# A change to a kernel

A Trainium2 kernel in raw Bass. Each change is traced through the code before it is run; then its result is given, and at the end why.

## The inputs

From the reference program:

~~~python
D_MODEL = 1024
BATCH = 1
SEQ = 256
DEPTH = 2
CONV_CH = D_MODEL // 4
CONV_WIDTH = 31
MOBA_HEADS = 4
MOBA_HEAD_DIM = D_MODEL // 16
MOBA_WIDTH = MOBA_HEADS * MOBA_HEAD_DIM
MOBA_BLOCK = 256
MOBA_TOPK = 3
MOBA_Q_CHUNK = 64
GLA_HEADS = 4
GLA_WIDTH = D_MODEL // 2
GLA_DV = GLA_WIDTH // GLA_HEADS
GLA_DK = GLA_DV // 2
GLA_GATE_RANK = 16
GLA_TAU = 16.0
GLA_CHUNK = 32
MIX_WIDTH = CONV_CH + MOBA_WIDTH + GLA_WIDTH
D_FF = 2816
FFN_CONV_WIDTH = 3
NORM_EPS = 1e-6
NEG_INF = -1e30
COL_A = 2 * CONV_CH
COL_B = 3 * MOBA_WIDTH
COL_C_Q = GLA_HEADS * GLA_DK
COL_C_K = GLA_HEADS * GLA_DK
COL_C_V = GLA_WIDTH
COL_C_G = GLA_GATE_RANK
COL_C_R = GLA_WIDTH
COL_C = COL_C_Q + COL_C_K + COL_C_V + COL_C_G + COL_C_R
IN_COLS = COL_A + COL_B + COL_C
CTX_LEN = 256
GRID_W = 64
HEAD_DIM = 64
N_HEADS = D_MODEL // HEAD_DIM
NA_HEADS = N_HEADS // 2
WA_HEADS = N_HEADS - NA_HEADS
WA_KV_HEADS = max(1, WA_HEADS // 4)
NA_KH = 8
NA_KW = 16
WA_WINDOW = 128
WA_BLOCK = 128
N_MOD = 9
def setup_inputs(seed=0):
    out = dict(first_inputs(seed))
    for name, value in second_inputs(seed + 1).items():
        if name != "x":
            out[name + "_2"] = value
    return out
def setup_inputs(seed=0):
    import zlib
    import numpy as np
    out = dict(_drawn_inputs(seed))
    spreads = {}
    factors = {'conv_b': 2.856,
     'conv_ln_b': 5.712,
     'ffn_conv_b': 2.914,
     'b_ada_2': 2.778,
     'norm_g_2': 8.0,
     'qk_norm_g_2': 8.0,
     'na_rpb_2': 8.0,
     'wa_sink_2': 8.0}
    for name, (base, spread) in spreads.items():
        noise = np.random.default_rng([zlib.crc32(name.encode()), seed]).standard_normal(out[name].shape)
        drawn = base * np.exp(spread * noise) if base else spread * noise
        out[name] = __import__('jax').numpy.asarray(drawn.astype(out[name].dtype))
    for name, factor in factors.items():
        out[name] = (out[name] * factor).astype(out[name].dtype)
    return out
~~~

## The kernel

This version passes the check below. Parts that the changes do not touch are left out, as marked.

~~~python
from contextlib import ExitStack
import numpy as np
import concourse.bass as bass
from concourse import mybir
F32 = mybir.dt.float32
F32R = mybir.dt.float32r
BF16 = mybir.dt.bfloat16
I32 = mybir.dt.int32
ALU = mybir.AluOpType
ACT = mybir.ActivationFunctionType
AX = mybir.AxisListType
P = 128
D = 1024
KT = D // P
SEQ = 256
# ... lines 16 to 22 left out
CHUNK = 32
# ... lines 24 to 34 left out
EPS = 1e-6
# ... lines 36 to 39 left out
_par = {}
# ... lines 41 to 43 left out
    _par[name] = _n
# ... lines 45 to 62 left out
_col("final_g", 8)
N_PAR = _n
# ... lines 65 to 74 left out
        self.l, self.blk, self.m0, self.pairs, self.ffn = l, blk, m0, pairs, ffn
def make_plan():
    blocks = []
    total = dict(u=0)
    def add(kind, units, **kw):
        blocks.append(Block(kind, units, total["u"], **kw))
        total["u"] += units
    def ffn(l, blk, groups, which=0):
        for a, b in groups:
            add("up", 4 * (b - a), l=l, blk=blk, m0=a, pairs=b - a, ffn=which)
            add("down", 2 * (b - a), l=l, blk=blk, m0=a, pairs=b - a, ffn=which)
    whole = ((0, PAIRS),)
    for l in range(DEPTH):
        add("in1", 23, l=l)
        add("out", 8, l=l, blk=1)
        ffn(l, 1, whole)
    for l in range(DEPTH):
        ffn(l, 2, GROUPS, 0)
        add("in2", 18, l=l)
        add("out", 8, l=l, blk=2)
# ... lines 95 to 97 left out
def first_unit(kind, l, blk=0):
    return next(b.u for b in PLAN if b.kind == kind and b.l == l and b.blk == blk)
def up_unit(l, blk, ffn, m, q):
    b = next(b for b in PLAN if b.kind == "up" and (b.l, b.blk, b.ffn) == (l, blk, ffn) and b.m0 <= m < b.m0 + b.pairs)
    return b.u + 4 * (m - b.m0) + q
def down_unit(l, blk, ffn, half, j):
    b = next(b for b in PLAN if b.kind == "down" and (b.l, b.blk, b.ffn) == (l, blk, ffn)
             and b.m0 <= j < b.m0 + b.pairs)
    return b.u + half * b.pairs + j - b.m0
# ... lines 107 to 117 stand in the diff
        self.sq = count["sq"]
        self.rs = count["rs"]
        self.sc = count["sc"]
        self.hr = count["hr"]
        self.pair = count["pair"]
        self.grp = count["grp"]
        self.qk = count["qk"]
        self.nm = count["nm"]
class Old:
    def __init__(self, s, ring, tok, gate):
        self.s, self.ring, self.tok, self.gate = s, ring, tok, gate
G = None
MIX1_UNITS = [0, 1, 2, 3, 10, 11, 12, G, 13, 14, 15, 16, 17, 18, G, 4, 5, G, 6, 7, 8, G, 9, G, 19, G, 20, G, 21, G, 22]
OUT_UNITS = [0, 2, 4, 6, 1, 3, 5, 7]
MIX1_OUT = [1, G, 3, G, 5, G, 7, G, G, 0, 2, 4, 6]
# ... lines 133 to 135 left out
def make_streams():
    count = {s: dict(tok=0, v=0, upd=0, sq=0, rs=0, sc=0, hr=0, pair=0, grp=0, qk=0, nm=0) for s in "AB"}
    stages = dict(A=[], B=[])
    mode = dict(A=None, B=None)
    def add(s, kind, steps, solo, more, **kw):
        c = count[s]
        mixing = kind == "mix1" or (kind == "norm" and kw["blk"] == 1 and kw["which"] == 0)
        ring = 4 if solo and not mixing else 2
        st = Stage(s, kind, steps, c, solo, ring, mode[s] is not None and mode[s] != ring, **kw)
        mode[s] = ring
        stages[s].append(st)
        c["v"] += sum(u is not None for u in steps)
        for name, n in more.items():
# ... lines 149 to 156 stand in the diff
            steps += [up_unit(l, blk, which, m, q) for m in range(a, b) for q in range(4)]
            steps += [down_unit(l, blk, which, half, j) for half in range(2) for j in range(a, b)]
        tok = count[s]["tok"] + PAIRS + 2 * len(GROUPS) - 1
        add(s, "ffn", steps, solo, dict(tok=PAIRS + 2 * len(GROUPS), pair=PAIRS), l=l, blk=blk, ffn=which)
        return Old(s, 4 if solo else 2, tok, None if blk == 1 else (l, 2 * which))
    def mix1(l):
        u0 = first_unit("in1", l)
        o0 = first_unit("out", l, 1)
        steps = [G if u is G else u0 + u for u in MIX1_UNITS]
        steps += [G] * 6
        steps += [G if u is G else o0 + u for u in MIX1_OUT]
        tok = count["A"]["tok"] + 9
        add("A", "mix1", steps, True, dict(tok=10, sq=3, rs=3, hr=4, grp=4), l=l)
        return Old("A", 2, tok, None)
    def in2(s, l, solo, kv_only, late=False):
# ... lines 172 to 174 left out
        if kv_only:
            steps = ka + [va[0], G, va[1], G, va[2], va[3]] + [kv[0], kv[1], G, G]
        else:
            steps = qa + [ka[0], G, ka[1], G, ka[2], ka[3]] + [va[0], G, va[1], G, va[2], va[3]] + kv
            steps += [qb[0], G, qb[1], G, qb[2], qb[3]] + ([] if late else [G, G])
        n = 2 if kv_only else 4
        return add(s, "in2", steps, solo, dict(tok=5 if kv_only else 9 - late, qk=n, rs=n), l=l, kv_only=kv_only,
                   late=late)
    def att2(s, l, solo, proj):
        add(s, "att2", [G] * (19 if solo else 3 * 18), solo, dict(tok=16 + proj.late, grp=16), l=l, proj=proj)
    def out2(s, l, solo):
        o = first_unit("out", l, 2)
        add(s, "out2", [o + u for u in OUT_UNITS], solo, dict(tok=2), l=l)
        return Old(s, 4 if solo else 2, count[s]["tok"] - 1, (l, 1))
    old = None
    for l in range(DEPTH):
# ... lines 191 to 197 stand in the diff
            last = l == DEPTH - 1
            if s == "B" and last:
                norm(s, False, 2, 0, l, old)
                old = ffn(s, False, l, 2, 0)
                norm(s, False, 2, 1, l, old)
                in2(s, l, False, True)
                continue
            norm(s, False, 2, 0, l, old)
            old = ffn(s, False, l, 2, 0)
            norm(s, False, 2, 1, l, old)
            att2(s, l, last, in2(s, l, False, False, last))
            old = out2(s, l, last)
            norm(s, last, 2, 2, l, old)
            old = ffn(s, last, l, 2, 1)
        if s == "A":
            add("A", "end", [G], True, dict(upd=1), old=old)
    return stages, count
STAGES, COUNT = make_streams()
class Visit:
    def __init__(self, s, stage, i, unit):
        self.s, self.stage, self.i, self.unit = s, stage, i, unit
        self.g, self.final, self.ada = None, False, 0
def make_order():
    todo = {s: [Visit(s, st, i, u) for st in STAGES[s] for i, u in enumerate(st.steps)] for s in "AB"}
    joint = next(i for i, v in enumerate(todo["A"]) if not v.stage.solo)
# ... lines 223 to 240 left out
    def a_may():
        return ia < len(a) and (a[ia].unit is None or len(open_units) <= (LAG if a[ia].unit in shared else 0)) \
            and not (a[ia].stage.solo and ib < len(b)) \
# ... lines 244 to 264 left out
    for v in order:
# ... lines 266 to 271 left out
        v.final = v.s == "B" or v.unit not in shared
# ... lines 273 to 276 left out
def place_ada():
    t = 0
    for v in ORDER:
        st = v.stage
        if v.unit is None or not v.final or t >= ADA_UNITS:
# ... lines 282 to 291 left out
        if st.kind == "ffn" and st.blk == 1 and st.l == DEPTH - 1 and left == 1:
            assert t == 3 * KT, t
    assert t == ADA_UNITS, t
place_ada()
def visits_until():
    n = dict(A=0, B=0)
    out = {}
    for v in ORDER:
        if v.unit is not None:
            n[v.s] += 1
            if v.final:
# ... lines 303 to 306 left out
    def __init__(self, i, tok, q, keys, v, scale=1.0, causal=None, bias=None, window=None, sink=None, si=0, yi=0,
                 out=None, dst=None):
        self.i, self.tok, self.q, self.keys, self.v, self.scale = i, tok, q, keys, v, scale
# ... lines 310 to 312 left out
class Counter:
    def __init__(self):
        self.steps = 0
        self.mm = None
def bcast_last(ap, n):
    return ap.unsqueeze(2).to_broadcast([ap.shape[0], ap.shape[1], n])
def bcast_mid(ap, n):
    return ap.unsqueeze(1).to_broadcast([ap.shape[0], n, ap.shape[1]])
def flat(ap):
    return ap.rearrange("p a b -> p (a b)")
# ... lines 323 to 328 stand in the diff
        self.par_in = new("par_in")
        self.mask_in = new("mask_in")
        self.cond_in = new("cond_in")
        self.cond_ready = new("cond_ready")
        self.stored = new("stored")
        self.at_zero = new("at_zero")
        self.expo_ready = new("expo_ready")
# ... lines 336 to 370 left out
class StreamSemaphores:
    def __init__(self, new, s):
        self.done = new("done" + s)
        self.evac = new("evac" + s)
        self.upd = new("upd" + s)
        self.fin = new("fin" + s)
        self.squared = new("squared" + s)
        self.summed = new("summed" + s)
        self.stats = new("stats" + s)
        self.var = new("var" + s)
        self.r0 = new("r0" + s)
        self.rstd = new("rstd" + s)
        self.spread = new("spread" + s)
# ... lines 384 to 409 left out
FIRST_JOINT = next(i for i, st in enumerate(STAGES["A"]) if not st.solo)
KV_FIRST = [st.tok + 5 for st in STAGES["B"] if st.kind == "in2"]
KV_READY = [st.tok + (5 if st.kv_only else 8) for st in STAGES["B"] if st.kind == "in2"]
def build_kernel(nc, xT, ctxT, wstream, adastream, par, const, imask, cond, outT):
    with ExitStack() as ctx:
# ... lines 415 to 428 left out
        SC = at("SC", 178 * K + 256, [P, 2, D])
        small = [186 * K + 256]
        def sb(name, shape, dt=F32):
            t = at(name, small[0], shape, dt)
            small[0] += (4 * int(np.prod(shape[1:])) + 31) // 32 * 32
            return t
        PAR = sb("PAR", [P, N_PAR])
        CON = sb("CON", [P, N_CONST])
        MASKI = sb("MASKI", [P, P], I32)
        MOD = sb("MOD", [P, DEPTH, MODS, 2])
        GAIN = sb("GAIN", [P, DEPTH, 3, KT, 2])
# ... lines 440 to 445 stand in the diff
        AA, AB = 72 * K + 192, 124 * K + 192
        for s, h_at, x_at, arena in ((A, 40 * K + 192, 150 * K + 256, AA), (B, 56 * K + 192, 158 * K + 256, AB)):
            n = s.name
            s.sem = StreamSemaphores(lambda name: ctx.enter_context(nc.semaphore(name)), n)
            s.X = at("X" + n, x_at, [P, KT, SEQ])
            s.H_hi = at("H_hi" + n, h_at, [P, KT, SEQ], F32R)
            s.H_lo = at("H_lo" + n, h_at + 8 * K, [P, KT, SEQ], F32R)
            s.TMP = at("TMP" + n, h_at + 8 * K, [P, KT, SEQ])
# ... lines 454 to 460 left out
            s.V_ = sb("V_" + n, [P, 16])
            s.T_ = sb("T_" + n, [P, 16])
            s.R0 = sb("R0" + n, [P, 16])
            s.RS = sb("RS" + n, [P, 16])
            s.G_ = sb("G_" + n, [P, 2])
            s.NM = sb("NM" + n, [P, 2, 2])
            s.SM = sb("SM" + n, [P, 2, 2])
            s.RI = sb("RI" + n, [P, 2, 2])
            s.ES = sb("ES" + n, [P, 2, 2])
        A.SQ = [at("SQA0", AA + 30 * K, [P, 4, SEQ]), at("SQA1", AA + 34 * K, [P, 4, SEQ])]
        B.SQ = [at("SQB0", AB + 20 * K, [P, 4, SEQ]), at("SQB1", AB, [P, 4, SEQ])]
        A.SG = at("SGA", AA + 28 * K, [P, 2 * SEQ])
        B.SG = at("SGB", AB + 24 * K, [P, 2 * SEQ])
        U = at("U", AA + 24 * K, [P, 4, SEQ])
        A.PR = at("PRA", AA + 18 * K, [P, 2, 2, 512])
        A.PTS = at("PTSA", AA + 26 * K, [P, 2, 2, 512])
        B.PR = at("PRB", AB + 18 * K, [P, 2, 2, SEQ])
        B.PTS = at("PTSB", AB + 22 * K, [P, 2, 2, SEQ])
        ROT = at("ROT", AA + 34 * K, [P, 4, SEQ])
# ... lines 480 to 487 left out
        QKG = at("QKG", AA + 16 * K, [P, 4, SEQ])
        KD = at("KD", AA + 20 * K, [P, 2, SEQ])
# ... lines 490 to 496 left out
        ST = at("ST", AA + 30 * K, [P, NCH, 2, P])
# ... lines 498 to 503 left out
        AC = at("AC", AA + 49 * K, [P, 2, SEQ])
# ... lines 505 to 508 left out
        def ps(st, tok):
            if st.ring == 4:
                return slots[tok % 4]
            return slots[tok % 2 + (2 if st.s == "B" else 0)]
# ... lines 513 to 525 left out
        def par1(name, i=0, rows=slice(0, P)):
            o = _par[name] + i
            return PAR[rows, o:o + 1]
# ... lines 529 to 579 left out
        def _(sp):
            half = KT // 2
            sp.dma_start(A.X[:, 0:half, :], xT[:, 0:half, :]).then_inc(S.x_in, 16)
            sp.dma_start(A.X[:, half:KT, :], xT[:, half:KT, :]).then_inc(S.x_in, 16)
            sp.dma_start(CON[:, 0:CON_HEAD], const[:, 0:CON_HEAD]).then_inc(S.head_in, 16)
            sp.dma_start(PAR[:, 0:PAR_HEAD], par[:, 0:PAR_HEAD]).then_inc(S.head_in, 16)
# ... lines 586 to 598 left out
            sp.dma_start(PAR[:, PAR_HEAD:], par[:, PAR_HEAD:]).then_inc(S.par_in, 16)
# ... lines 600 to 603 left out
            sp.dma_start(B.X[:, :, :], ctxT).then_inc(S.ctx_in, 16)
# ... lines 605 to 617 left out
            sp.wait_ge(A.sem.evac, st.old.tok)
            sp.dma_start(outT[:, 0:half, :], A.X[:, 0:half, :]).then_inc(S.stored, 16)
            sp.wait_ge(A.sem.upd, st.upd + 1)
            sp.dma_start(outT[:, half:half + 2, :], A.X[:, half:half + 2, :]).then_inc(S.stored, 16)
            sp.wait_ge(A.sem.evac, st.old.tok + 1)
            sp.dma_start(outT[:, half + 2:KT, :], A.X[:, half + 2:KT, :]).then_inc(S.stored, 16)
            sp.wait_ge(S.stored, 48)
        @block.gpsimd
        def _(pool):
            def root(s, rs, n):
                pool.wait_ge(s.sem.var, rs + 1)
                pool.tensor_tensor(s.R0[:, 0:n], s.V_[:, 0:n], EXPO[:, 0:n], ALU.pow).then_inc(s.sem.r0, 1)
# ... lines 630 to 640 left out
            def norm(s, st):
# ... lines 642 to 646 left out
            def final(s, st):
# ... lines 648 to 699 left out
        def _(pe):
            now = Counter()
            def open_token(s, st, tok):
                n = st.ring
                need = tok - n + 1
                if st.fresh and tok < st.tok + n:
                    need = max(need, st.tok)
                    if s is A and st.solo and st.blk == 2:
                        pe.wait_ge(B.sem.evac, COUNT["B"]["tok"])
                if s is B and tok < n:
                    pe.wait_ge(A.sem.evac, STAGES["A"][FIRST_JOINT].tok)
                wait(pe, s.sem.evac, need)
# ... lines 712 to 721 left out
            def feat(s, st, tok, q, h_need=None, lead=0):
                wl, wh = weights()
                b = blocks(st, tok)
                for t in range(2):
                    for k in range(4):
# ... lines 727 to 730 left out
                        mm = three(b[:, 2 * (q // 2) + t, :], wl[:, c], wh[:, c], s.H_lo[:, kt, :], s.H_hi[:, kt, :],
                                   kt == 4 * lead and t == 0, kt == 7 - 4 * lead)
                mm.then_inc(s.sem.done, 1)
            def token(s, st, tok, q):
                wl, wh = weights()
                o = 256 * (q // 2)
                for tt in range(2):
                    out = ps(st, tok)[:, tt, o:o + 256]
                    tk = slice(P * tt, P * tt + P)
                    for k in range(4):
                        kt = 4 * (q % 2) + k
                        c = slice(256 * k, 256 * k + 256)
                        pe.matmul(out, s.H_lo[:, kt, tk], wh[:, c], start=q == 0 and k == 0, stop=False,
                                  skip_group_check=True)
                        pe.matmul(out, s.H_hi[:, kt, tk], wl[:, c], start=False, stop=False, skip_group_check=True)
                        mm = pe.matmul(out, s.H_hi[:, kt, tk], wh[:, c], start=False, stop=kt == KT - 1,
                                       skip_group_check=True)
                mm.then_inc(s.sem.done, 1)
            def stats(s, p, cols, rhs, width):
                for c, tiles in enumerate(cols):
                    for i, b in enumerate(tiles):
                        mm = pe.matmul(p[:, 0, width * c:width * c + width], b, rhs, start=c == 0 and i == 0,
                                       stop=i == len(tiles) - 1, skip_group_check=True)
                mm.then_inc(s.sem.stats, 1)
            def spread(s, rs, outs):
                pe.wait_ge(s.sem.rstd, rs + 1)
                for out, src, rep in outs:
                    if rep == P:
                        mm = pe.transpose(out, src.to_broadcast([P, P]), ident)
                    for h in range(2 if rep == 64 else 0):
                        mm = pe.matmul(out[64 * h:64 * h + 64], src[:, h:h + 1].to_broadcast([P, 64]), ident,
                                       start=True, stop=True, skip_group_check=True)
                mm.then_inc(s.sem.spread, 1)
            def norm_sums(s, st):
                open_token(s, st, st.tok)
                p = ps(st, st.tok)
                for i, kt in enumerate((0, 4, 6)):
                    pe.wait_ge(s.sem.summed, 3 * st.nm + i + 1)
                    for tt in range(2):
                        mm = pe.matmul(p[:, 0, tt:tt + 1], s.SQ[kt // 4][:, kt % 4, P * tt:P * tt + P],
                                       con("ones", 1), start=i == 0 and tt == 0, stop=i == 2, skip_group_check=True)
                mm.then_inc(s.sem.stats, 1)
            def norm_spread(s, st):
# ... lines 774 to 787 stand in the diff
                yield
            def ffn(s, st):
                tok, pair = st.tok, st.pair
                first = True
                for a, b in GROUPS:
                    for m in range(a, b):
                        open_token(s, st, tok)
                        for q in range(4):
                            feat(s, st, tok, q, (lambda kt: st.hr - 8 + kt + 1) if first and q < 2 else None)
# ... lines 797 to 799 left out
                    for half in range(2):
                        open_token(s, st, tok)
                        out = blocks(st, tok)
                        for j in range(a, b):
                            wl, wh = weights()
                            pe.wait_ge(s.sem.hid_ready, pair + j + 1)
                            for k in range(2):
                                for t in range(4):
                                    c = slice(512 * k + P * t, 512 * k + P * t + P)
                                    x = slice(SEQ * k, SEQ * k + SEQ)
                                    mm = three(out[:, t, :], wl[:, c], wh[:, c], s.HID[:, j - a, 1, x],
                                               s.HID[:, j - a, 0, x], j == a and k == 0 and t % 2 == 0,
                                               j == b - 1 and k == 1)
                            mm.then_inc(s.sem.done, 1)
                            yield
                        tok += 1
            def out_units(s, st, tok, qs, h_need):
                for i in qs:
                    q = OUT_UNITS[i]
                    if q in (0, 4):
                        open_token(s, st, tok + q // 4)
                    feat(s, st, tok + q // 4, q % 4, h_need)
                    yield
            def scores(s, st, g):
                if st.kind == "mix1":
                    open_glue(g.tok)
                else:
                    open_token(s, st, g.tok)
                p = group_ps(st, g)
                for n, k in enumerate(g.keys):
                    for h in range(2):
                        b = slice(64 * h, 64 * h + 64)
                        mm = pe.matmul(p[:, h, SEQ * n:SEQ * n + SEQ], g.q[b], k[b], start=True, stop=True,
                                       skip_group_check=True)
                mm.then_inc(s.sem.scores, 1)
            def probs_t(s, st, g):
                pe.wait_ge(s.sem.probs, g.i + 1)
                p, pr = group_ps(st, g), buffers(s, st)[0]
                for h in range(2):
                    for kb in range(g.nk // P):
                        mm = pe.transpose(p[:, h, P * kb:P * kb + P], pr[:, g.i % 2, h, P * kb:P * kb + P], ident)
                mm.then_inc(s.sem.probsT, 1)
            def weighted(s, st, g):
# ... lines 843 to 845 left out
                for kb in range(n):
                    for h in range(2):
                        mm = pe.matmul(p[64 * h:64 * h + 64, 0, 0:P], g.v(h, kb), pts[:, g.i % 2, h, P * kb:P * kb + P],
                                       start=kb == 0, stop=kb == n - 1, skip_group_check=True)
                mm.then_inc(s.sem.pv, 1)
            def mix1(s, st):
# ... lines 852 to 860 left out
                for kt in range(KT):
                    c = slice(P * kt, P * kt + P)
                    mm = three(ps(st, tok + 1)[:, 0, 0:SEQ], wl[:, c], wh[:, c], s.H_lo[:, kt, :], s.H_hi[:, kt, :],
                               kt == 0, kt == KT - 1)
                mm.then_inc(s.sem.done, 1)
                yield
                open_token(s, st, tok + 2)
                for q in range(4):
                    feat(s, st, tok + 2, q)
                    yield
                    if q == 1:
                        open_glue(n0)
                        pe.wait_ge(s.sem.evac, tok + 2)
                        for t in range(2):
                            o = _par[f"gate_w{l}"] + P * t
                            mm = pe.matmul(glue(n0)[:, 0, SEQ * t:SEQ * t + SEQ], PAR[0:16, o:o + P],
                                           GG[0:16, :], start=True, stop=True, skip_group_check=True)
                        mm.then_inc(S.gate_logits, 1)
# ... lines 879 to 885 left out
                for tt in range(2):
                    for t in range(2):
                        o = SEQ * tt + P * t
                        mm = pe.transpose(glue(n0 + 1)[:, 0, o:o + P], KD[:, t, P * tt:P * tt + P], ident)
                mm.then_inc(S.kdT, 1)
                open_glue(n0 + 2)
                for tt in range(2):
                    for pair in range(2):
                        for par_ in range(2):
# ... lines 895 to 897 left out
                            mm = pe.matmul(glue(n0 + 2)[:, par_, c:c + P], QKG[b, 2 + pair, tk], QKG[b, pair, tk],
                                           start=True, stop=True, skip_group_check=True)
                mm.then_inc(S.attnT, 1)
                yield
                open_token(s, st, tok + 4)
                for q in range(4):
                    feat(s, st, tok + 4, q)
                    yield
                    if q == 1:
                        pe.wait_ge(s.sem.evac, tok + 4)
                        pe.wait_ge(S.glue, n0 + 2)
                        for i in range(2):
                            open_glue(n0 + 3 + i)
                            for c0, h in ((x, y) for x in (2 * i, 4 + 2 * i) for y in range(4)):
                                for c in range(c0, min(c0 + 2, NCH - 1)):
                                    r = slice(CHUNK * (c % 4), CHUNK * (c % 4) + CHUNK)
                                    o = (c // 4) * 256 + (h // 2) * 128
                                    mm = pe.matmul(glue(n0 + 3 + i)[64 * (h % 2):64 * (h % 2) + 64, c % 2, o:o + P],
                                                   KDT[r, c // 4, 64 * h:64 * h + 64], VG[r, c // 4, P * h:P * h + P],
                                                   start=True, stop=True, skip_group_check=True)
                            mm.then_inc(S.d_state, 1)
                        yield
                open_token(s, st, tok + 5)
                for q in range(2):
                    token(s, st, tok + 5, q)
                    yield
                    if q == 0:
# ... lines 925 to 928 left out
                        for tt, pair in ((x, y) for x in range(2) for y in range(2)):
                            o = pair * SEQ + tt * P
                            for h in range(2):
                                pe.matmul(out[:, h, o:o + P], VG[:, tt, 256 * pair + P * h:256 * pair + P * h + P],
                                          AT[:, 4 * h + 2 * tt + pair, :], start=True, stop=False,
                                          skip_group_check=True)
                            for c in range(max(4 * tt, 1), 4 * tt + 4):
                                o2 = pair * SEQ + c * CHUNK
                                for h in range(2):
                                    b = slice(64 * h, 64 * h + 64)
                                    mm = pe.matmul(out[:, h, o2:o2 + CHUNK], ST[b, c, pair, :],
                                                   QKG[b, pair, CHUNK * c:CHUNK * c + CHUNK], start=False,
                                                   stop=c == 4 * tt + 3, skip_group_check=True)
                        mm.then_inc(S.gla_o, 1)
# ... lines 943 to 967 left out
                pe.wait_ge(s.sem.squared, st.sq + 1)
# ... lines 969 to 993 left out
                for t in range(2):
                    mm = pe.matmul(ln[:, 1, 0:SEQ], con("mean256", 128), AC[:, t, :], start=t == 0, stop=t == 1,
                                   skip_group_check=True)
                mm.then_inc(S.mu, 1)
# ... lines 998 to 1001 left out
                pe.wait_ge(s.sem.squared, st.sq + 2)
# ... lines 1003 to 1008 left out
                pe.wait_ge(s.sem.squared, st.sq + 3)
# ... lines 1010 to 1022 left out
            def qk_sums(s, st, n, tok, at=None):
# ... lines 1024 to 1026 left out
                sq = ROT if at else s.SQ2[:, n % 2, :, :]
# ... lines 1028 to 1034 left out
            def v_tail(s, st, tok):
                pe.wait_ge(s.sem.vt_in, st.l + 1)
                for tt in range(2):
                    mm = pe.transpose(ps(st, tok)[:, 1, P * tt:P * tt + P], s.VT[:, P * tt:P * tt + P], ident)
                mm.then_inc(s.sem.vt_out, 1)
# ... lines 1040 to 1139 left out
            table = dict(norm=norm, final=final, mix1=mix1, ffn=ffn, in2=in2, att2=att2, out2=out2, end=end)
# ... lines 1141 to 1143 left out
            for n, v in enumerate(ORDER):
# ... lines 1145 to 1152 left out
        def _(act):
# ... lines 1154 to 1163 left out
            def squares(s, st):
                if st.old is None and s is A and st.blk == 1:
                    act.wait_ge(S.x_in, 32)
                    for i in range(2):
                        if i == 0:
                            act.activation(s.SQ[0][:, :, :], s.X[:, 0:4, :], ACT.Square).then_inc(s.sem.squared, 1)
                        else:
                            act.activation(s.SQ[1][:, 0:2, :], s.X[:, 4:6, :], ACT.Square).then_inc(s.sem.squared, 1)
                            act.activation(s.SQ[1][:, 2:4, :], s.X[:, 6:8, :], ACT.Square).then_inc(s.sem.squared, 1)
                    return
                if st.old is None:
                    if s is A:
                        act.wait_ge(s.sem.fin, 1)
                    else:
                        act.wait_ge(S.ctx_in, 16)
                else:
                    act.wait_ge(s.sem.evac, st.old.tok)
                act.activation(s.SQ[0][:, :, :], s.X[:, 0:4, :], ACT.Square).then_inc(s.sem.squared, 1)
                if st.old is not None:
                    act.wait_ge(s.sem.upd, st.upd + 1)
                act.activation(s.SQ[1][:, 0:2, :], s.X[:, 4:6, :], ACT.Square).then_inc(s.sem.squared, 1)
                if st.old is not None:
# ... lines 1186 to 1192 stand in the diff
                    for kt in range(4 * part, 4 * part + 4):
                        act.wait_ge(s.sem.scaled, st.sc + kt + 1)
                        if st.blk == 1:
                            act.activation(s.H_hi[:, kt, :], s.TMP[:, kt, :], ACT.Copy).then_inc(s.sem.h_hi, 1)
                        else:
                            act.activation(s.H_hi[:, kt, :], s.TMP[:, kt, :], ACT.Identity, bias=shift_of(s, st, kt))\
                               .then_inc(s.sem.h_hi, 1)
                    yield
            def final(s, st):
                squares(s, st)
# ... lines 1203 to 1205 left out
            def ffn(s, st):
                for i, (a, b) in enumerate(GROUPS):
                    first = st.tok + (i and GROUPS[0][1] - GROUPS[0][0] + 2)
                    v = st.v + (i and 6 * (GROUPS[0][1] - GROUPS[0][0]))
                    for n in range(6 * (b - a)):
                        m, j = n // 4 - 1, n % 4
                        if 0 <= m < b - a:
                            p = blocks(st, first + m)
                            pair = st.pair + a + m
                            if j == 0:
                                act.wait_ge(s.sem.done, v + 4 * m + 4)
                                if st.blk == 1:
                                    o = _par[f"ffn_conv{st.l}"] + 16 * (a + m)
                                    wait(act, s.sem.hid_f32, pair)
                                    for k in range(4):
                                        c = o + 4 * k
                                        x = act.activation(U[:, k, :], p[:, k, :], ACT.Identity, scale=PAR[:, c + 2:c + 3],
                                                           bias=PAR[:, c + 3:c + 4])
# ... lines 1224 to 1257 left out
            def y_part(s, st, g):
                act.wait_ge(s.sem.pv, g.i + 1)
                act.activation(s.H_hi[g.out], ps(st, g.tok)[:, 0, 0:P], ACT.Copy).then_inc(s.sem.y_hi, 1)
            def mix1(s, st):
# ... lines 1262 to 1272 left out
                act.activation(GG[0:16, :], ps(st, tok + 1)[0:16, 0, 0:SEQ], ACT.Copy).then_inc(s.sem.evac, 1)
# ... lines 1274 to 1300 left out
                act.activation(VG[:, :, :], ps(st, tok + 3)[:, :, :], ACT.Copy).then_inc(s.sem.evac, 1)
# ... lines 1302 to 1334 left out
                act.activation(V1[:, :, :], ps(st, tok + 5)[:, :, 0:SEQ], ACT.Copy).then_inc(s.sem.evac, 1)
# ... lines 1336 to 1338 left out
                act.activation(SQ_GLA[:, :, :], OG[:, :, :], ACT.Square).then_inc(s.sem.squared, 1)
# ... lines 1340 to 1374 left out
                act.activation(SQ_LN[:, :, :], AC[:, :, :], ACT.Square).then_inc(s.sem.squared, 1)
                act.wait_ge(S.glue, n0 + 10)
                act.activation(SQ_MOBA[:, :, :], OM[:, :, :], ACT.Square).then_inc(s.sem.squared, 1)
# ... lines 1378 to 1415 left out
            def att2(s, st):
# ... lines 1417 to 1421 left out
                for k in range(n + 3 if st.solo else n + 2):
                    if st.solo:
                        if k == 0:
                            act.wait_ge(s.sem.evac, st.proj.tok + 7)
# ... lines 1426 to 1468 left out
        def _(dve):
            count = Counter()
            ada_count = Counter()
            def step(ins):
                count.steps += 1
                ins.then_inc(S.dve_step, 1)
                dve.wait_ge(S.dve_step, count.steps)
# ... lines 1476 to 1495 left out
            def mods(l, w):
                a = 3 * KT * w
                dve.wait_ge(S.mod_sums, MODS * l + a + 3 * KT)
# ... lines 1499 to 1503 left out
                dve.tensor_tensor(GAIN[:, l, w, :, :], GAIN[:, l, w, :, :], bcast_last(PAR[:, o:o + KT], 2), ALU.mult)
                dve.tensor_scalar(GATE[:, l, w, :, :], m[:, 2 * KT:, :], 1.0 if w == 1 else 0.5, None, ALU.mult)\
                    .then_inc(S.gain_ready, 1)
            def rstd(s, st, rs, src, n, size, eps):
                variance(s, rs, src, n, size, eps)
                refine(s, rs, n)
            def variance(s, rs, src, n, size, eps):
                dve.wait_ge(s.sem.stats, rs + 1)
                dve.tensor_scalar(s.V_[:, 0:n], src, 1.0 / size, eps, ALU.mult, ALU.add).then_inc(s.sem.var, 1)
            def refine(s, rs, n):
                dve.wait_ge(s.sem.r0, rs + 1)
                step(dve.scalar_tensor_tensor(s.T_[:, 0:n], s.R0[:, 0:n], -0.5, s.R0[:, 0:n], ALU.mult, ALU.mult))
                step(dve.tensor_tensor(s.T_[:, 0:n], s.T_[:, 0:n], s.V_[:, 0:n], ALU.mult))
                dve.scalar_tensor_tensor(s.RS[:, 0:n], s.T_[:, 0:n], 1.5, s.R0[:, 0:n], ALU.add, ALU.mult)\
                   .then_inc(s.sem.rstd, 1)
            def release(sem, value, evac, tok):
                dve.wait_ge(sem, value)
                wait(dve, evac, tok)
                dve.sem_inc(evac, 1)
            def update_half(s, st, gate, tok, m, hb):
                p, kt = ps(st, tok), 4 * m + 2 * hb
                if gate is None:
                    a = dve.tensor_tensor(s.X[:, kt:kt + 2, :], blocks(st, tok)[:, 2 * hb:2 * hb + 2, :],
                                          s.X[:, kt:kt + 2, :], ALU.add)
                else:
                    l, w = gate
                    for t in range(2):
                        a = dve.scalar_tensor_tensor(s.X[:, kt + t, :], p[:, hb, SEQ * t:SEQ * t + SEQ],
                                                     GATE[:, l, w, kt + t, s.half:s.half + 1], s.X[:, kt + t, :],
                                                     ALU.mult, ALU.add)
# ... lines 1534 to 1539 left out
            def finish_update(s, st):
                if st.old is None:
                    return
                dve.wait_ge(s.sem.done, st.v)
                wait(dve, s.sem.evac, st.old.tok)
                update_half(s, st.old, st.old.gate, st.old.tok, 1, 0).then_inc(s.sem.upd, 1)
                update_half(s, st.old, st.old.gate, st.old.tok, 1, 1).then_inc(s.sem.evac, 1)
            def add_squares(s, st):
                a, b = s.SQ
                dve.wait_ge(s.sem.squared, st.sq + 1)
                step(dve.tensor_tensor(a[:, 0:2, :], a[:, 0:2, :], a[:, 2:4, :], ALU.add))
                dve.tensor_tensor(a[:, 0, :], a[:, 0, :], a[:, 1, :], ALU.add).then_inc(s.sem.summed, 1)
                for i in range(2):
                    dve.wait_ge(s.sem.squared, st.sq + 2 + i)
                    dve.tensor_tensor(b[:, 2 * i, :], b[:, 2 * i, :], b[:, 2 * i + 1, :], ALU.add)\
                       .then_inc(s.sem.summed, 1)
# ... lines 1556 to 1565 stand in the diff
                                             ALU.mult, ALU.mult).then_inc(s.sem.scaled, 1)
                def low(kt):
                    dve.wait_ge(s.sem.h_hi, st.sc + kt + 1)
                    if st.blk == 1:
                        a = dve.tensor_tensor(s.H_lo[:, kt, :], s.TMP[:, kt, :], s.H_hi[:, kt, :].bitcast(F32),
                                              ALU.subtract)
                    else:
                        a = dve.scalar_tensor_tensor(s.H_lo[:, kt, :], s.TMP[:, kt, :], shift_of(s, st, kt),
                                                     s.H_hi[:, kt, :].bitcast(F32), ALU.add, ALU.subtract)
                    a.then_inc(s.sem.h_ready, 1)
# ... lines 1576 to 1581 stand in the diff
                    low(kt - 2)
                    scale(kt)
                low(3)
                yield
                for kt in range(5, KT):
                    scale(kt)
                    if kt == KT - 1:
                        release(s.sem.scaled, st.sc + KT, s.sem.evac, tok)
                    low(kt - 1)
                low(KT - 1)
                yield
# ... lines 1593 to 1608 stand in the diff
                for i, (a, b) in enumerate(GROUPS):
                    first = st.tok + (i and GROUPS[0][1] - GROUPS[0][0] + 2)
                    v = st.v + (i and 6 * (GROUPS[0][1] - GROUPS[0][0]))
                    for n in range(6 * (b - a)):
                        m, j = n // 4 - 1, n % 4
                        if n == 0 and i:
                            update(s, st, gate, first - 1, 1, v)
                        if n == 5 * (b - a):
                            update(s, st, gate, first + b - a, 0, v + n)
                        if 0 <= m < b - a:
                            p, tok = blocks(st, first + m), first + m
                            pair = st.pair + a + m
                            if j == 0 and st.blk == 1:
                                o = _par[f"ffn_conv{st.l}"] + 16 * (a + m)
                                def tap(k, b4):
                                    c = o + 4 * b4 + 2 - k
                                    return dve.scalar_tensor_tensor(U[:, b4, k:SEQ], p[:, b4, 0:SEQ - k],
                                                                    PAR[:, c:c + 1], U[:, b4, k:SEQ], ALU.mult,
                                                                    ALU.add)
# ... lines 1628 to 1636 left out
                                release(s.sem.conv2, 2 * pair + 2, s.sem.evac, tok)
                            if j == 1:
                                dve.wait_ge(s.sem.silued, pair + 1)
                                out = s.HF[:, m, 1, :]
                                if st.blk == 1:
                                    dve.tensor_tensor(out, s.SG[:, :], flat(U[:, 2:4, :]), ALU.mult)\
                                       .then_inc(s.sem.hid_f32, 1)
                                else:
                                    dve.tensor_tensor(out.rearrange("p (a b) -> p a b", a=2),
                                                      s.SG[:, :].rearrange("p (a b) -> p a b", a=2), p[:, 2:4, :],
                                                      ALU.mult).then_inc(s.sem.hid_f32, 1)
                                    release(s.sem.hid_f32, pair + 1, s.sem.evac, tok)
# ... lines 1649 to 1653 left out
            def maxima(s, st, g):
# ... lines 1655 to 1667 left out
                sc = p[:, :, 0:g.nk]
                if g.sink is None and g.scale == 1.0:
                    dve.tensor_reduce(s.NM[:, b, :], sc, AX.X, ALU.max, negate=True).then_inc(s.sem.negmax, 1)
# ... lines 1671 to 1699 left out
            def mix1(s, st):
# ... lines 1701 to 1758 left out
                dve.sem_inc(S.gla_in, 1)
# ... lines 1760 to 1786 left out
                for c in range(NCH - 1):
                    for pair in range(2):
                        dve.wait_ge(S.state, 16 * l + 2 * c + pair + 1)
                        e = CHUNK * c + CHUNK - 1
                        dve.scalar_tensor_tensor(ST[:, c + 1, pair, :], ST[:, c, pair, :], EG[:, pair, e:e + 1],
                                                 ST[:, c + 1, pair, :], ALU.mult, ALU.add).then_inc(S.state, 1)
# ... lines 1793 to 1829 left out
                dve.wait_ge(s.sem.spread, st.rs + 1)
                dve.wait_ge(S.r_gain, l + 1)
                step(dve.tensor_tensor(OG[:, :, :], OG[:, :, :], gla[:, :, :], ALU.mult))
                release(s.sem.spread, st.rs + 1, s.sem.evac, tok + 7)
# ... lines 1834 to 1858 left out
                dve.wait_ge(s.sem.spread, st.rs + 2)
# ... lines 1860 to 1866 left out
                dve.wait_ge(s.sem.spread, st.rs + 3)
# ... lines 1868 to 1880 left out
            def qk_scaled(s, st, n, spread):
# ... lines 1882 to 1886 left out
                dve.wait_ge(s.sem.spread, st.rs + n + 1)
# ... lines 1888 to 1901 left out
            def q_rope(s, i):
                if 0 <= i < 4:
                    rope(s.Q[:, 4:8, :], ROT[:, :, :], 4, i)
                if i == 3:
                    dve.sem_inc(s.sem.roped, 1)
            def q_copy(s, st):
# ... lines 1908 to 1910 left out
                release(s.sem.vt_out, st.l + 1, s.sem.evac, st.tok + 7)
            def in2(s, st):
# ... lines 1913 to 1918 left out
                def sums(n, t):
# ... lines 1920 to 1940 left out
                if st.kv_only:
# ... lines 1942 to 1962 left out
                    release(s.sem.vt_out, l + 1, s.sem.evac, tok + 4)
# ... lines 1964 to 2012 left out
            def att2(s, st):
# ... lines 2014 to 2020 left out
                for k in range(n + 3 if st.solo else n + 2):
                    if st.solo:
                        pr = st.proj
                        if k == 0:
                            q_copy(s, pr)
                        if k == 1:
                            variance(s, pr.rs + 3, ps(st, st.tok)[:, 0, 0:16], 16, 64, EPS)
# ... lines 2028 to 2059 left out
            def end(s, st):
                finish_update(s, st)
                yield
            table = dict(norm=norm, final=final, mix1=mix1, ffn=ffn, in2=in2, att2=att2, out2=out2, end=end)
            dve.wait_ge(S.x_in, 32)
            dve.wait_ge(S.head_in, 32)
            at_step = {}
            for n, v in enumerate(ORDER):
                if 2 <= n < 2 + AHEAD:
                    split(n - 2)
# ... lines 2070 to 2075 stand in the diff
                if v.final:
                    split(v.g + AHEAD)
                if v.i == 0:
                    at_step[v.s] = table[v.stage.kind](streams[v.s], v.stage)
                next(at_step[v.s])
                for _ in range(v.ada):
                    ada()
def _constants():
    C_ = np.zeros((P, N_CONST), np.float32)
    def put(name, a):
        o = _par["c_" + name]
# ... lines 2087 to 2116 left out
def _parameters(a):
    out = np.zeros((P, N_PAR), np.float32)
    def put(name, v):
        o = _par[name]
# ... lines 2121 to 2153 left out
    for st in PLAN:
# ... lines 2155 to 2208 left out
~~~

## The check

Each version is built for the chip and then run in the instruction-level simulator with its race detector on. The run must end, and the outputs must be finite and agree with the reference within bounds. A version can fail by a data race, a semaphore race, a deadlock, NaN or inf, wrong values, a read of memory that it has not written, or a refusal by the build. The simulator fills memory that was never written with NaN and refuses most reads of bytes that still belong to an earlier tile.

## Change 1, to the kernel above

~~~diff
--- before.py
+++ after.py
@@ -107,11 +107,11 @@
 QB_ORDER = np.concatenate([np.arange(64) + 64 * h for t in range(4) for h in (t, t + 4)])
 class Stage:
     def __init__(self, s, kind, steps, count, solo, ring, fresh, l=0, blk=0, which=0, ffn=0, old=None, kv_only=False,
-                 late=False, proj=None):
+                 late=False, proj=None, fused=False):
         self.s, self.kind, self.steps = s, kind, steps
         self.solo, self.ring, self.fresh = solo, ring, fresh
         self.l, self.blk, self.which, self.ffn, self.old, self.kv_only = l, blk, which, ffn, old, kv_only
-        self.late, self.proj = late, proj
+        self.late, self.proj, self.fused = late, proj, fused
         self.tok = count["tok"]
         self.v = count["v"]
         self.upd = count["upd"]
@@ -149,8 +149,9 @@
             c[name] += n
         return st
     def norm(s, solo, blk, which, l, old):
-        add(s, "norm", [G, G, G, G], solo, dict(tok=1, upd=1 if old else 0, sq=3, rs=1, sc=8, hr=8, nm=1), l=l,
-            blk=blk, which=which, old=old)
+        fused = s == "A" and old is None and blk == 2
+        add(s, "norm", [G, G, G, G], solo, dict(tok=1, upd=1 if old else 0, sq=0 if fused else 3, rs=1, sc=8, hr=8,
+                                                nm=0 if fused else 1), l=l, blk=blk, which=which, old=old, fused=fused)
     def ffn(s, solo, l, blk, which):
         steps = []
         for a, b in GROUPS:
@@ -191,7 +192,7 @@
         norm("A", True, 1, 0, l, old)
         norm("A", True, 1, 1, l, mix1(l))
         old = ffn("A", True, l, 1, 0)
-    add("A", "final", [G, G, G], True, dict(tok=1, upd=1, sq=3, rs=1, nm=1), blk=1, old=old)
+    add("A", "final", [G, G, G], True, dict(tok=1, upd=1, sq=3, rs=1), blk=1, old=old)
     for s in "AB":
         old = None
         for l in range(DEPTH):
@@ -323,6 +324,7 @@
 class Semaphores:
     def __init__(self, new):
         self.x_in = new("x_in")
+        self.weights_two = new("weights_two")
         self.head_in = new("head_in")
         self.ctx_in = new("ctx_in")
         self.con_in = new("con_in")
@@ -440,6 +442,7 @@
         GATE = sb("GATE", [P, DEPTH, 3, KT, 2])
         EXPO = sb("EXPO", [P, 16])
         NS = sb("NS", [P, DEPTH, 8])
+        TWO = sb("TWO", [P, KT, 2])
         S = Semaphores(lambda name: ctx.enter_context(nc.semaphore(name)))
         A, B = Stream("A", 0), Stream("B", 1)
         streams = dict(A=A, B=B)
@@ -774,14 +777,31 @@
                 p = ps(st, st.tok)
                 spread(s, st.rs, [(p[:, 1, P * tt:P * tt + P], s.RS[:, tt:tt + 1], P) for tt in range(2)])
             def norm(s, st):
-                norm_sums(s, st)
-                yield
-                norm_spread(s, st)
+                if st.fused:
+                    open_token(s, st, st.tok)
+                else:
+                    norm_sums(s, st)
+                yield
+                if st.fused:
+                    p = ps(st, st.tok)
+                    spread(s, st.rs, [(p[:, 1, P * tt:P * tt + P], s.RS[:, 2 + tt:3 + tt], P) for tt in range(2)])
+                else:
+                    norm_spread(s, st)
                 yield
                 yield
                 yield
             def final(s, st):
-                norm_sums(s, st)
+                open_token(s, st, st.tok)
+                pe.wait_ge(S.weights_two, 2)
+                p = ps(st, st.tok)
+                for i, (a, b) in enumerate(((0, 4), (4, 6), (6, 8))):
+                    pe.wait_ge(s.sem.squared, st.sq + i + 1)
+                    for kt in range(a, b):
+                        for tt in range(2):
+                            mm = pe.matmul(p[:, 0, 2 * tt:2 * tt + 2], s.SQ[kt // 4][:, kt % 4, P * tt:P * tt + P],
+                                           TWO[:, kt, :], start=kt == 0 and tt == 0, stop=kt == KT - 1,
+                                           skip_group_check=True)
+                mm.then_inc(s.sem.stats, 1)
                 yield
                 norm_spread(s, st)
                 yield
@@ -1186,7 +1206,8 @@
                     act.wait_ge(s.sem.evac, st.old.tok + 1)
                 act.activation(s.SQ[1][:, 2:4, :], s.X[:, 6:8, :], ACT.Square).then_inc(s.sem.squared, 1)
             def norm(s, st):
-                squares(s, st)
+                if not st.fused:
+                    squares(s, st)
                 yield
                 yield
                 for part in range(2):
@@ -1556,10 +1577,12 @@
             def norm(s, st):
                 tok = st.tok
                 p = ps(st, tok)
-                finish_update(s, st)
-                add_squares(s, st)
-                yield
-                rstd(s, st, st.rs, p[:, 0, 0:2], 2, D, EPS)
+                if not st.fused:
+                    finish_update(s, st)
+                    add_squares(s, st)
+                yield
+                if not st.fused:
+                    rstd(s, st, st.rs, p[:, 0, 0:2], 2, D, EPS)
                 yield
                 def scale(kt):
                     dve.scalar_tensor_tensor(s.TMP[:, kt, :], s.X[:, kt, :], gain_of(s, st, kt), p[:, 1, 0:SEQ],
@@ -1576,6 +1599,8 @@
                 if st.blk == 2:
                     dve.wait_ge(S.gain_ready, 3 * st.l + st.which + 1)
                 dve.wait_ge(s.sem.spread, st.rs + 1)
+                if st.fused:
+                    dve.wait_ge(s.sem.fin, KT)
                 scale(0)
                 scale(1)
                 for kt in range(2, 5):
@@ -1593,16 +1618,24 @@
             def final(s, st):
                 p = ps(st, st.tok)
                 finish_update(s, st)
-                add_squares(s, st)
-                yield
-                rstd(s, st, st.rs, p[:, 0, 0:2], 2, D, EPS)
+                yield
+                sums = p[:, 0, 0:4].rearrange("p (t w) -> p w t", w=2)
+                rstd(s, st, st.rs, sums[:, 0, :], 2, D, EPS)
+                dve.wait_ge(s.sem.rstd, st.rs + 1)
+                step(dve.tensor_tensor(s.T_[:, 0:2], s.RS[:, 0:2], s.RS[:, 0:2], ALU.mult))
+                step(dve.scalar_tensor_tensor(s.T_[:, 0:2], s.T_[:, 0:2], 1.0 / D, sums[:, 1, :], ALU.mult, ALU.mult))
+                dve.tensor_scalar(s.V_[:, 0:2], s.T_[:, 0:2], 1.0, EPS, ALU.mult, ALU.add).then_inc(s.sem.var, 1)
+                dve.wait_ge(s.sem.r0, st.rs + 2)
+                step(dve.scalar_tensor_tensor(s.T_[:, 0:2], s.R0[:, 0:2], -0.5, s.R0[:, 0:2], ALU.mult, ALU.mult))
+                step(dve.tensor_tensor(s.T_[:, 0:2], s.T_[:, 0:2], s.V_[:, 0:2], ALU.mult))
+                dve.scalar_tensor_tensor(s.RS[:, 2:4], s.T_[:, 0:2], 1.5, s.R0[:, 0:2], ALU.add, ALU.mult)\
+                   .then_inc(s.sem.rstd, 1)
                 yield
                 dve.wait_ge(s.sem.spread, st.rs + 1)
                 for kt in range(KT):
-                    a = dve.scalar_tensor_tensor(s.X[:, kt, :], s.X[:, kt, :], par1("final_g", kt), p[:, 1, 0:SEQ],
-                                                 ALU.mult, ALU.mult)
-                a.then_inc(s.sem.fin, 1)
-                release(s.sem.fin, 1, s.sem.evac, st.tok)
+                    dve.scalar_tensor_tensor(s.X[:, kt, :], s.X[:, kt, :], par1("final_g", kt), p[:, 1, 0:SEQ],
+                                             ALU.mult, ALU.mult).then_inc(s.sem.fin, 1)
+                release(s.sem.fin, KT, s.sem.evac, st.tok)
                 yield
             def ffn(s, st):
                 gate = None if st.blk == 1 else (st.l, 2 * st.ffn)
@@ -2070,6 +2103,9 @@
                 if n == FIRST_STEPS:
                     dve.wait_ge(S.par_in, 16)
                     dve.wait_ge(S.con_in, 16)
+                    g = PAR[:, _par["final_g"]:_par["final_g"] + KT]
+                    dve.memset(TWO[:, :, 0], 1.0).then_inc(S.weights_two, 1)
+                    dve.tensor_tensor(TWO[:, :, 1], g, g, ALU.mult).then_inc(S.weights_two, 1)
                     for l in range(DEPTH):
                         o = _par[f"sink{l}"]
                         step(dve.tensor_scalar(NS[:, l, :], PAR[:, o:o + 8], -1.0, None, ALU.mult))
~~~

### Trace

1. Hunks in order.
 - `Stage` gains `fused`.
 - `norm` in `make_streams`: for A with `old is None` and `blk == 2`, it counts `sq=0`, `nm=0`, and still `rs=1`, `tok=1`, `sc=8`, `hr=8`.
 - `final`: counts lose `nm`; `rs=1` and `sq=3` stay.
 - New semaphore `weights_two`; new SBUF tensor `TWO` `[P, KT, 2]`, 64 bytes per partition.
 - PE `norm`: the fused form opens its token and spreads `RS[:, 2:4]`. PE `final`: 16 matmuls on raw squares into bank 0, columns 0:4.
 - ACT `norm`: no `squares` when fused.
 - DVE `norm`: no `finish_update`, `add_squares` or `rstd` when fused; a new wait `fin >= KT`.
 - DVE `final`: two roots; `fin` rises once per kt.
 - DVE main loop: fills `TWO` at `FIRST_STEPS`.

2. Which stages are fused? In the joint loop `old = None` holds only at l=0, so exactly one A stage is fused: `norm("A", False, 2, 0, 0, None)`, straight after `final`. A's norms in block 1 have `blk == 1`; B is excluded by `s == "A"`.

3. `TWO`: are its bytes written before PE reads them? DVE waits `par_in >= 16`, then the memset and the multiply of `final_g` by itself each increment `weights_two`. They write disjoint columns, so no order between them is needed. PE waits `weights_two >= 2` before the first matmul. Both operands are fp32 SBUF. `FIRST_STEPS` is unprinted, but its block already loads parameters. The SBUF growth is 64 bytes and the full total cannot be formed.

4. PE `final` matmuls. First trip kt=0, tt=0: output columns 0:2, `start=True`. The Trainium skill's PSUM page says this clears the written bits of the bank over the written quadrants. kt=0, tt=1: columns 2:4, `start=False`, bits clear, so it overwrites. kt=4 uses `SQ[1][:, 0]` after `squared >= sq+2`; kt=7 uses `SQ[1][:, 3]` after `sq+3`, with `stop=True`. ACT increments `squared` for 0:4, 4:6 and 6:8, which agrees with the ranges. Each tt yields sum x² in column 2tt and sum g²x² in column 2tt+1. DVE's view `(t w) -> w t` takes 0,2 and then 1,3. The layout agrees.

5. Does the second root race on `V_`, `T_`, `R0`? The first `refine` ends with `rstd` = rs+1, and DVE waits for it before rewriting `T_`. Both `T_` products are stepped. `V_` is then written and `var` rises to rs+2. Pool's `root(s, rs, n)` waits `var >= rs+1`; the fused norm's rs is one more than final's, so it answers that second variance. The formula rstd²·sum(g²x²)/D + EPS is the variance that the norm needs. DVE reads `R0` after `r0 >= rs+2`. `RS[:, 2:4]` is disjoint from the `RS[:, 0:2]` that PE may still be transposing. Ordered.

6. Could DVE stop at `r0 >= st.rs + 2`? It waits in final's second visit for the Pool root belonging to the next A stage. Pool needs no DVE result before that unless a B visit with a root stands earlier in `ORDER`. The ordering lines and Pool's `norm` body are left out, so this remains possible but unproved.

7. PSUM banks in this pair of stages: DVE reads bank 0 of the slot while PE transposes into `p[:, 1]`, a different bank. The fused stage is `fresh` (ring 4 to 2), so `open_token` waits `evac >= st.tok`, meeting final's `release(s.sem.fin, KT, ...)`. DVE increments `fin` eight times, and the fused `scale(0)` waits for 8, so X is complete. ACT's old `fin >= 1` wait goes away with its only matching call. Clean.

8. Now the counts that continue past the fused stage. Let R be `final.rs`; `fused.rs` is R+1. Per semaphore, the increments are:
 - `var`: final gives two. Total after final: R+2.
 - `r0`: Pool in final and in the norm. R+2.
 - `rstd`: final gives two. R+2.
 - `spread`: final one, fused one. R+2.
 - `summed`: neither stage gives any, and `nm` stands still for both.
 - `squared`: final three, fused none, and `sq` agrees.
 - `stats`: final gives one, from `mm.then_inc(s.sem.stats, 1)` outside the loops. The fused PE path runs `open_token` and `spread` only, and `norm_sums`, which held the norm's `stats` increment, is skipped. Total R+1.
 So `stats` is one behind `rs` once the fused stage has passed. Is it made up anywhere?

9. Follow the next user on A. After the fused norm comes `ffn(s, False, 0, 2, 0)`, with no `rs` count, then `norm(s, False, 2, 1, 0, old)` with rs = R+2. It is not fused, since `old` is set. PE `norm_sums` ends with `mm.then_inc(s.sem.stats, 1)`: total R+2. DVE runs `rstd` → `variance`, whose first line is `dve.wait_ge(s.sem.stats, rs + 1)`, that is `stats >= R+3`.
 Concretely, from A's counts: each of two layers has norm 1, mix1 3, norm 1, so R=10. After final `stats` is 11, fused leaves 11, this norm's PE part makes 12, and DVE waits for 13.

10. Could a later PE instruction supply 13? The next A increment belongs to `in2`, whose sums need H_hi and H_lo from this norm. PE's own norm visit first goes into `spread`, which waits `rstd >= rs+1` = 13, while `rstd` is 12 and DVE is the engine that raises it. PE stops there; Pool waits for `var` 13. B uses its own `stats` semaphore. No printed line of the diff adds an A increment. DVE, PE and Pool wait on each other for ever.

11. Was the unmodified count really one per `rs`? `norm` and `final` each had one `norm_sums`, and `variance` waits on exactly `rs + 1`, so removing one increment while keeping `rs=1` must leave every later wait one short.

12. Weighing. The possible Pool order trouble of step 6 would also be a hang. Data flow, banks and arithmetic of the fusion itself hold. The missing `stats` increment is certain on every schedule and is met at A's second joint norm. Forecast: the run stops there without finishing.

Verdict before the run: it deadlocks (chance of passing: 4 in 100).

### Result

The version deadlocked.

~~~text
DeadlockException: Deadlock detected!
simulate(): machine quiescent with 38 timeline(s) still parked — deadlock:
  core 0 I-10642: parked on SemWait { wait: SyncWait { sync_type: semaphore, id: 162, ant_name: Some("rstdA"), wait_mode: sem_ge_imm, wait_value: Some(13), wait_reg: None }, receive_overhead_ns: 29 }
  core 0 I-1626: parked on SemWait { wait: SyncWait { sync_type: semaphore, id: 160, ant_name: Some("varA"), wait_mode: sem_ge_imm, wait_value: Some(13), wait_reg: None }, receive_overhead_ns: 35 }
[cut]
~~~

## Trying a fix

Steps 8 to 10 found it: `rstdA` and `varA` both wait for 13 because `stats` reaches only 12; the cut message omits DVE's own wait. The fused stage can supply one `stats` increment. DVE can raise it there, after its own counted wait in `final`.

~~~diff
--- before.py
+++ after.py
@@ -1582,5 +1582,7 @@
                     add_squares(s, st)
                 yield
-                if not st.fused:
+                if st.fused:
+                    dve.sem_inc(s.sem.stats, 1)
+                else:
                     rstd(s, st, st.rs, p[:, 0, 0:2], 2, D, EPS)
                 yield
~~~

After `final` `stats` is 11, the fused visit makes it 12, and the next `norm_sums` makes it 13, as DVE expects; every later count shifts with it. The increment follows DVE's wait for 11 in program order, so it cannot release that wait early. Two engines now raise `stats`, and the later wait counts both. The remaining risk lies in left-out lines that relied on the removed `fin`, `squared` or `summed` steps, and in races the hang concealed. Chance of passing: 84 in 100.

The patched version passed the check.

The run confirms that one added `stats` increment in the fused stage lets the kernel end with right values, and shows no race in the simulator; the patched version was not run on a chip. The patch cures the fault: it adds no wait and gives up no part of the change. An increment from PE in the fused `norm`, after its `spread`, is another place to mend.

## Why change 1 failed

The deciding rule comes from the code: `variance` waits for `stats` at `rs + 1`, so each counted root needs one `stats` increment. Before the change every `norm` and `final` ran `norm_sums`, which gave it. On a chip the same waits would never be met (not run); the Trainium skill's page on debugging hangs names unsatisfiable semaphore waits as a usual cause.

The trace in hindsight. Steps 8 and 9 decided it, and both hold; step 10 foresaw the waits of PE and Pool. Step 6's doubt, a hang at `r0 >= st.rs + 2`, rested on left-out Pool and ordering lines. The patched version keeps that wait and runs to the end, so the doubt is settled for this order. Step 3 leaned on the unprinted value of `FIRST_STEPS`; the passing run shows no stall at `weights_two` either.

To carry over. When a stage's work is folded into another stage but its counter still advances, tally every semaphore waited on through that counter, here `stats`, `var`, `r0`, `rstd` and `spread`, up to the next ordinary stage.
